# A change to a kernel

A Trainium2 kernel in raw Bass. Each change is traced through the code before it is run; then its result is given, and at the end why.

## The inputs

From the reference program:

~~~python
D_MODEL = 1024
BATCH = 1
SEQ = 256
DEPTH = 2
CHUNK = 64
Q_BLOCK = 128
HEAD_DIM = 64
D_MIX = D_MODEL
A_HEADS = 6
A_LEFT_CHUNKS = 8
A_REL_MAX = 128
A_NUM_REL = CHUNK + A_REL_MAX
B_HEADS = 5
IDX_HEADS = 8
IDX_DIM = 32
TOPK_MAX = 256
C_HEADS = 5
C_Q_RANK = 384
C_KV_RANK = 256
C_NOPE = 64
C_ROPE = 32
C_V = 64
D_FF = 2816
ROPE_THETA = 10000.0
EPS = 1e-6
NEG = -1e30
A_W = A_HEADS * HEAD_DIM
B_W = B_HEADS * HEAD_DIM
C_W = C_HEADS * C_V
IN_SIZES = (A_W, A_W, A_W, B_W, B_W, B_W, IDX_HEADS * IDX_DIM, IDX_DIM, IDX_HEADS,
            C_Q_RANK, C_KV_RANK, C_ROPE)
D_IN = 3 * A_W + 3 * B_W + IDX_HEADS * IDX_DIM + IDX_DIM + IDX_HEADS + C_Q_RANK + C_KV_RANK + C_ROPE
DEPTH_2 = 1
CTX_LEN = 256
GRID_W = 64
ML_WIDTH = D_MODEL // 2
ML_HEADS = 4
ML_HEAD_DIM = ML_WIDTH // ML_HEADS
ML_CHUNK = 128
GLA_WIDTH = D_MODEL - ML_WIDTH
GLA_HEADS = 4
GLA_DV = GLA_WIDTH // GLA_HEADS
GLA_KEY_WIDTH = GLA_WIDTH // 2
GLA_DK = GLA_KEY_WIDTH // GLA_HEADS
GLA_RANK = 16
def setup_inputs(seed=0):
    out = dict(first_inputs(seed))
    for name, value in second_inputs(seed + 1).items():
        if name != "x":
            out[name + "_2"] = value
    return out
def setup_inputs(seed=0):
    import zlib
    import numpy as np
    out = dict(_drawn_inputs(seed))
    spreads = {}
    factors = {'a_rel_bias': 3.405,
     'c_q_norm': 8.0,
     'c_kv_norm': 6.835,
     'ffn2_norm': 3.423,
     'b_mod_2': 2.813,
     'norm1_g_2': 7.836,
     'ml_norm_g_2': 64.0,
     'gla_alpha_b_2': 7.131,
     'gla_norm_g_2': 21.65,
     'norm2_g_2': 52.08,
     'norm_f_g_2': 8.463,
     'ml_conv_w_2': 6.406}
    for name, (base, spread) in spreads.items():
        noise = np.random.default_rng([zlib.crc32(name.encode()), seed]).standard_normal(out[name].shape)
        drawn = base * np.exp(spread * noise) if base else spread * noise
        out[name] = jnp.asarray(drawn.astype(out[name].dtype))
    for name, factor in factors.items():
        out[name] = (out[name] * factor).astype(out[name].dtype)
    return out
~~~

## The kernel

This version passes the check below. Parts that the changes do not touch are left out, as marked.

~~~python
import numpy as np
import concourse.bass as bass
from concourse import mybir
from contextlib import ExitStack
F32 = mybir.dt.float32
U32 = mybir.dt.uint32
F32R = mybir.dt.float32r
ALU = mybir.AluOpType
ACT = mybir.ActivationFunctionType
AX = mybir.AxisListType
NEG = -1e30
LOW = -3e38
EPS = 1e-6
# ... lines 14 to 18 left out
        self.sem, self.n, self.k = sem, 0, 0
    def up(self):
        self.n += 1
        return self.sem, 1
    def last(self):
        return self.sem, self.n
    def next(self):
        self.k += 1
        return self.sem, self.k
# ... lines 28 to 30 left out
    def up(self):
        self.n += 16
        return self.sem, 16
    def next(self):
        self.k += 16
        return self.sem, self.k
# ... lines 37 to 53 left out
        self.stage, self.freed, self.after = stage, freed, after
def build(nc, A, out):
    ctx = ExitStack()
    with ctx:
# ... lines 58 to 64 left out
        PB = [BANK_PAIRS[i // 2][:, i % 2 * 512:(i % 2 + 1) * 512] for i in range(8)]
        NS, SLOT, BIGN = 5, 2240, 18468
        with (nc.sbuf_tensor("RAW", [128, NS * SLOT], F32) as RAW, nc.sbuf_tensor("HTF", [128, 8192], F32) as HTF,
              nc.sbuf_tensor("BIG", [128, BIGN], F32) as BIG, nc.sbuf_tensor("HIF", [128, NS * SLOT], F32) as HIF):
# ... lines 69 to 80 left out
        MODC = sb("MODC", 128, 64)
        SM = sb("SM", 128, 256)
        ONES = sb("ONES", 128, 128)
# ... lines 84 to 86 left out
        v_step, s_step = sig("v_step"), sig("s_step")
# ... lines 88 to 92 left out
        MEM = [(RAW, HIGH, LOWS, i * SLOT, i * SLOT) for i in range(NS)] + \
# ... lines 94 to 96 left out
        first_high, first_low = sig("first_high"), sig("first_low")
# ... lines 98 to 102 left out
        out_done, bank_full, query_done = sig("out_done"), sig("bank_full"), sig("query_done")
        TILES, tenant = [], [None] * NX
        def plan(src, shape, freed, after, split=True, stage=None, slots=NS):
# ... lines 106 to 111 left out
            raw, high, low, a, c = MEM[i]
# ... lines 113 to 179 left out
        SECOND = plan_second()
# ... lines 181 to 196 left out
        made = {"high": 0, "low": 0}
        def highs(e, t):
            highs_upto(e, FAR_HIGH[t.n])
        def highs_upto(e, n):
            while made["high"] < n:
                u = TILES[made["high"]]
                made["high"] += 1
                if u.split:
                    e.wait_ge(slot_in[u.slot].sem, 16 * u.visit)
                    e.activation(u.h, u.raw, ACT.Copy).then_inc(*high_done.up())
        def lows(e, t):
            lows_upto(e, FAR_LOW[t.n])
        def lows_upto(e, n):
            while made["low"] < n:
                u = TILES[made["low"]]
                made["low"] += 1
# ... lines 213 to 215 left out
        def high_piece(e, t, x):
            q = slice(4 * x, 4 * x + 4)
            made["high"] = t.n + 1
# ... lines 219 to 222 left out
            e.activation(t.h[:, q, :], t.raw[:, q, :], ACT.Copy).then_inc(*(high_done if x else first_high).up())
        def low_piece(e, t, x):
            q = slice(4 * x, 4 * x + 4)
            made["low"] = t.n + 1
# ... lines 227 to 230 left out
            e.tensor_tensor(t.l[:, q, :], t.raw[:, q, :], t.h[:, q, :].bitcast(F32),
                            ALU.subtract).then_inc(*(low_done if x else first_low).up())
        def tile_ready(e, t):
# ... lines 234 to 240 stand in the diff
            e.tensor_tensor(t.l[:, q, :], t.raw[:, q, :], t.h[:, q, :].bitcast(F32),
                            ALU.subtract).then_inc(*(low_done if x else first_low).up())
        def mm3(e, o, ls, rs, first=0, end=None):
# ... lines 244 to 278 left out
        def setup_tensor(e):
            e.wait_ge(ones_done.sem, 1)
            for _ in range(8):
                e.matmul(PB[4][:, 0:128], ONES[:, :], ONES[:, :], start=True, stop=True)
            e.wait_ge(ident_in.sem, 16)
        def setup_vector(e):
            e.memset(ONES[:, :], 1.0).then_inc(*ones_done.up())
# ... lines 286 to 289 left out
        sq_done, ms_done, rs_done = sig("sq_done"), sig("ms_done"), sig("rs_done")
        hn_v, hn_s = sig("hn_v"), sig("hn_s")
        sqrt_tried = sig("sqrt_tried")
        turned, ht_high, ht_low, ht_shift = sig("turned"), sig("ht_high"), sig("ht_low"), sig("ht_shift")
# ... lines 294 to 302 stand in the diff
        def squares_pieces(e, pieces, hn):
            for b, lo, hi, arrived in pieces:
                e.wait_ge(*arrived)
                e.activation(hn[:, b, lo:hi], X[:, b, lo:hi], ACT.Square, scale=1.0 / 32,
                             accum_out=SQ[:, 2 * b + (lo > 0):2 * b + (lo > 0) + 1]).then_inc(*sq_done.up())
        def sqrt_scalar(e, dst):
            e.wait_ge(*ms_done.next())
            e.activation(dst, dst, ACT.Sqrt).then_inc(*rs_done.up())
        counted = {"sq": 0}
        def rstd_vector(e, pieces):
# ... lines 313 to 315 left out
            e.scalar_tensor_tensor(RSTD, parts[:, 0, :], EPS, parts[:, 1, :], ALU.add, ALU.add).then_inc(*v_step.up())
            e.wait_ge(*v_step.last())
            e.reciprocal(RSTD, RSTD).then_inc(*ms_done.up())
        def rstd_of(e, views, n, dst, junk):
            for i, v in enumerate(views):
                x = e.tensor_tensor_reduce(out=junk[:, i * n:(i + 1) * n], in0=v, in1=v, scale=1.0, scalar=0.0,
                                           op0=ALU.mult, op1=ALU.add, accum_out=dst[:, i:i + 1])
            x.then_inc(*v_step.up())
            e.wait_ge(*v_step.last())
            e.tensor_scalar(dst, dst, 1.0 / n, EPS, ALU.mult, ALU.add).then_inc(*v_step.up())
            e.wait_ge(*v_step.last())
            e.reciprocal(dst, dst).then_inc(*ms_done.up())
        def normed_vector(e, pieces, hn):
            rstd_vector(e, pieces)
            e.wait_ge(*rs_done.next())
# ... lines 331 to 333 left out
        def normed_scalar(e, pieces, ready, x_before, hn, halves=0):
# ... lines 335 to 337 left out
            e.wait_ge(*rs_done.last())
            for j in range(4):
                q = slice(j * 256, (j + 1) * 256)
                e.activation(hn[:, 0, q], X[:, 0, q], ACT.Copy, scale=RSTD[:, 0:1]).then_inc(*hn_s.up())
# ... lines 342 to 368 left out
        def turn_scalar(e, gain, banks, arriving=None):
            turn_count["s"] += 1
            for kc in range(8):
                e.wait_ge(turned.sem, 8 * (turn_count["s"] - 1) + kc + 1)
                hd, _, ps = turned_views(kc, banks)
                e.activation(hd, ps, ACT.Copy, scale=1.0 if gain is None else gain(kc)).then_inc(*ht_high.up())
# ... lines 375 to 398 left out
        def turn_shifted_scalar(e, name):
            turn_count["s"] += 1
            for kc in range(8):
                e.wait_ge(*ht_shift.next())
                e.activation(HTH[:, kc, 0:256], HTF[:, 4096 + kc * 512:4096 + kc * 512 + 256],
                             ACT.Copy).then_inc(*ht_high.up())
# ... lines 405 to 450 left out
        def first_down(e, x):
# ... lines 452 to 456 left out
            e.tensor_tensor(t.l[:, x, :], t.raw[:, x, :], t.h[:, x, :].bitcast(F32),
                            ALU.subtract).then_inc(*(low_done if x else first_low).up())
# ... lines 459 to 467 left out
        def ffn_tensor(e, i):
            base = 22 * i
            context = i == 3
# ... lines 471 to 479 left out
            def down(f):
                w, c = FFN[i]["down"][f // 2], f % 3
                if (i, f) == (0, 0):
                    e.wait_ge(first_low.sem, 3)
# ... lines 484 to 497 left out
            for f in range(22):
# ... lines 499 to 503 left out
                if f == 0 and i == 0:
# ... lines 505 to 507 left out
                    for x in range(2):
                        e.wait_ge(*(low_done if x else first_low).at(1))
# ... lines 510 to 515 left out
                    e.wait_ge(first_low.sem, 2)
# ... lines 517 to 548 left out
        def ffn_vector(e, i):
# ... lines 550 to 552 left out
            context = i == 3
# ... lines 554 to 571 left out
            def modulation(t, n, w):
                if w == 0:
                    e.wait_ge(slot_in[t.slot].sem, 16 * t.visit)
                for h in range(2):
                    c, rows = 48 * w + 2 * n + h, t.raw[:, h, :]
                    x = e.tensor_tensor_reduce(out=F_HN[:, h, :] if n < 8 and w == 0 else rows, in0=rows, in1=CROW[w],
                                               scale=1.0, scalar=0.0, op0=ALU.mult, op1=ALU.add,
                                               accum_out=MODC[:, c:c + 1])
# ... lines 580 to 648 left out
        def ffn_scalar(e, i):
# ... lines 650 to 652 left out
            context = i == 3
# ... lines 654 to 697 left out
        bias_in, bias_masked = arrival("bias_in"), sig("bias_masked")
# ... lines 699 to 731 left out
        SHIFT, EXPSUM, RECIP = (SM[:, x:x + 2 * n].rearrange("p (a b) -> p a b", b=2)
# ... lines 733 to 760 left out
        PAIRS = []
# ... lines 762 to 1155 left out
        def hybrid_scalar(e, l):
# ... lines 1157 to 1162 left out
            for what, *a in ORDER:
                if what == "prod":
# ... lines 1165 to 1174 left out
                    e.activation(H[:, b, j * 280:(j + 1) * 280], prod_bank(n), ACT.Copy,
                                 scale=RSTD[:, b:b + 1]).then_inc(*win_read.up())
# ... lines 1177 to 1197 left out
                elif what == "score":
# ... lines 1199 to 1206 left out
                    for b in range(2):
                        x = e.activation(P_EXP[:, i % 2, PART[b]], score_bank(i)[:, PART[b]], ACT.Exp,
                                         scale=1.0 if PAIRS[i][2] is None else -1.0, bias=SHIFT[:, i % 2, b:b + 1], accum_out=EXPSUM[:, i % 4, b:b + 1])
# ... lines 1210 to 1251 left out
        bank_read_v, bank_read_s = sig("bank_read_v"), sig("bank_read_s")
# ... lines 1253 to 1256 left out
        MO = reg(2, 512)
# ... lines 1258 to 1262 left out
        AT_K = reg.at
        KTOK = reg(4, 512)
        VA = reg(4, 4, 129)
        GV, GR, GQ, GK = reg(4, 512), reg(2, 512), reg(2, 256), reg(2, 512)
# ... lines 1267 to 1293 left out
        HM = CTXF[:, 0:4, :]
        HMV = HM.rearrange("p (b q) n -> p b q n", q=2)
# ... lines 1296 to 1357 left out
        def read_of(name):
            _, engine, *_, nth, _ = USES[USE[name]]
            return (bank_read_v if engine == "V" else bank_read_s).at(nth)
# ... lines 1361 to 1394 left out
        HEADS_BEFORE, OT_BEFORE, MASKED_BEFORE = 28, 16, 2
        hm_done, mask_done = sig("hm_done"), sig("mask_done")
# ... lines 1397 to 1596 left out
        def mixer_vector(e):
# ... lines 1598 to 1703 left out
            def outputs_divided(n):
# ... lines 1705 to 1720 left out
                x.then_inc(*hm_done.up())
# ... lines 1722 to 1728 left out
            e.wait_ge(*read_of("VC0"))
            e.wait_ge(*read_of("VC1"))
            e.tensor_tensor(GT, GATES[:, :, 0:16], GB.unsqueeze(1).broadcast_to([128, 4, 16]), ALU.add).then_inc(*v_step.up())
# ... lines 1732 to 1787 left out
            for f in range(2):
                bv = BB[:, 1, f, :].rearrange("p (c t) -> p c t", t=64)
                lv = LA[:, 1, f, :].rearrange("p (c t) -> p c t", t=64)
                context = slice(256, 512)
# ... lines 1792 to 1806 left out
            e.wait_ge(*read_of("VD1"))
# ... lines 1808 to 1810 left out
            e.wait_ge(*read_of("GK0"))
# ... lines 1812 to 1865 left out
        def mixer_scalar(e):
# ... lines 1867 to 1871 left out
            def silu(dst, h):
                e.wait_ge(*conv_done.next())
                e.activation(dst[:, h, :], dst[:, h, :], ACT.Silu).then_inc(*conv_silu.up())
# ... lines 1875 to 1884 left out
            def own_keys(n):
                for p in range(2):
# ... lines 1887 to 1889 left out
                    e.activation(PS1[:, 2 * p:2 * p + 2, :].rearrange("p h t -> p (h t)"), PB[4 + p][:, 0:258],
                                 ACT.Copy).then_inc(*intra_read.up())
# ... lines 1892 to 1895 left out
            e.wait_ge(*read_of("LA11"))
            e.activation(BB, LA, ACT.Abs).then_inc(*s_step.up())
            e.wait_ge(*s_step.last())
            e.activation(BB, BB, ACT.Exp, scale=-1.0).then_inc(*s_step.up())
# ... lines 1900 to 1902 left out
            e.activation(LF_, LF_, ACT.Exp, scale=-1.0).then_inc(*s_step.up())
            e.wait_ge(*s_step.last())
            e.activation(BB, BB, ACT.Ln, bias=ONES[:, 0:1]).then_inc(*fn_out.up())
            e.activation(LF_, LF_, ACT.Ln, bias=ONES[0:8, 0:1]).then_inc(*fn_out.up())
# ... lines 1907 to 1924 left out
            def decay_powers(d):
# ... lines 1926 to 1931 left out
                e.activation(QQ[d], DIFF, ACT.Exp, scale=1.0 / 16).then_inc(*s_step.up())
                e.wait_ge(*s_step.last())
                e.activation(KK[d], DIFF, ACT.Exp, scale=-1.0 / 16)
                e.activation(QE[d], BB[:, d, :, 0:256], ACT.Exp, scale=1.0 / 16).then_inc(*gla_exp.up())
# ... lines 1936 to 1955 left out
            e.activation(IDENTR, IDENT, ACT.Copy)
            for d in range(2):
                for x in range(2):
                    y = e.activation(MASKR[d][:, x, :].rearrange("p (i t) -> p i t", i=2),
                                     MASK[:, d, :].unsqueeze(1).broadcast_to([128, 2, 128]), ACT.Copy)
# ... lines 1961 to 1972 left out
            own_keys(1)
            evacuate(e, "S", "GR10")
            own_keys(2)
# ... lines 1976 to 1981 stand in the diff
        copy_full, copy_s, copy_v = sig("copy_full"), sig("copy_s"), sig("copy_v")
        pair_full, pair_done = sig("pair_full"), sig("pair_done")
        add_full, carried, carry_read = sig("add_full"), sig("carried"), sig("carry_read")
        keep = Region(BIG, AT_A, AT_A + 3084 + 5120)
        KST = [keep(4, 256)]
        keep.at += 8
        KST.append(keep(4, 256))
        AT_PLACE = keep(4, 512)
        AT = [[shaped(AT_PLACE[:, 2 * d + b, :], (4, 128)) for b in range(2)] for d in range(2)]
        SS = [[keep(2, 128) for n in range(4)] for d in range(2)]
        CHUNKS = [[4, 5, 6, 7, 0, 1, 2, 3], [7, 6, 5, 4, 3, 2, 1, 0]]
        squares, oo_done, gated = sig("squares"), sig("oo_done"), sig("hg_done")
        MOD_ROWS = nc.dram_tensor("mod_rows", (2, 1024), F32, kind="Internal").ap()
        OO = BIG[:, AT_K + 2048:AT_K + 4096].rearrange("p (b n) -> p b n", b=2)
        R8 = SM[:, 224:240]
        TT = BIG[:, BIGN - 2048:BIGN - 1024]
        assert TT.shape[1] == 1024 and BIGN - 2048 == AT_K + 2048 + 2064 + 2048 + 1024
        def outputs_of(h, b):
            return PB[6 + h][:, b * 256:(b + 1) * 256]
# ... lines 2001 to 2004 left out
        def gla_tensor(e):
# ... lines 2006 to 2010 left out
            for d in (1, 0):
                if d == 0:
                    e.wait_ge(*read_of("GR10"))
                    e.wait_ge(*read_of("GR11"))
                    e.wait_ge(hm_done.sem, 4)
                for g in (1, 0):
# ... lines 2017 to 2019 left out
                    x.then_inc(*copy_full.up())
            def pairs(b):
                s = slice(b * 128, (b + 1) * 128)
                for d in range(2):
                    for f in range(2):
                        for h in range(2):
                            r = slice(64 * h, 64 * h + 64)
                            y = e.matmul(PB[4 + h][:, (2 * d + f) * 128:(2 * d + f + 1) * 128], KK[d][r, f, s], QQ[d][r, f, s],
                                         start=True, stop=True)
# ... lines 2029 to 2039 stand in the diff
                        for h in range(2):
                            k, v = f * 128 + 64 * h, f * 256 + 128 * h
                            y = e.matmul(PB[2 * d + 1][64 * h:64 * h + 64, f * 128:(f + 1) * 128], KST[d][:, b, k:k + 64],
                                         GV[:, b, v:v + 128], start=b == 2, stop=b == 3)
                y.then_inc(*add_full.up())
            def add(n):
                for f in range(2):
                    for d in range(2):
                        b, x = CHUNKS[d][n] // 2, CHUNKS[d][n] % 2
                        for h in range(2):
                            r, k, v = slice(64 * x, 64 * x + 64), f * 128 + 64 * h, f * 256 + 128 * h
                            y = e.matmul(state_bank(d, n)[64 * h:64 * h + 64, f * 128:(f + 1) * 128], KST[d][r, b, k:k + 64],
                                         GV[r, b, v:v + 128], start=True, stop=True)
                        if f == 1:
                            y.then_inc(*add_full.up())
            def carry(n):
                for d in range(2):
# ... lines 2057 to 2062 left out
                    for f in range(2):
                        for h in range(2):
                            r, c = slice(64 * h, 64 * h + 64), (2 * b + f) * 128
                            y = e.matmul(PB[6 + h][64 * x:64 * x + 64, c:c + 128], QE[d][r, f, ch * 64:(ch + 1) * 64],
                                         SS[d][n - 4][r, f, :], start=False,
# ... lines 2068 to 2096 stand in the diff
                    gm = GM[:, d, :].unsqueeze(1).broadcast_to([128, 2, 128])
                    av = [AT[d][b].rearrange("p (f x) t -> p f x t", x=2)[:, :, x, :] for x in range(2)]
                    for x in range(2):
                        pv = PB[4 + x][:, d * 256:(d + 1) * 256].rearrange("p (h t) -> p h t", h=2)
                        y = e.copy_predicated(av[x], gm.bitcast(U32), pv)
                y.then_inc(*pair_done.up())
            def update(n):
                for d in range(2):
# ... lines 2105 to 2108 left out
                    else:
                        e.wait_ge(carried.sem, 2 * (n - 4) + d + 1)
                    for f in range(2):
# ... lines 2112 to 2155 stand in the diff
            e.tensor_scalar(r, r, 1.0 / 128, EPS, ALU.mult, ALU.add).then_inc(*v_step.up())
            e.wait_ge(*v_step.last())
            e.reciprocal(r, r).then_inc(*ms_done.up())
        TURN_MIX = (4, 5, 1, 3)
        def mix_turn(e):
            e.wait_ge(*oo_done.next())
            for kc in range(4):
                if kc == 0:
                    e.wait_ge(pair_done.sem, 2)
                elif kc == 2:
                    e.wait_ge(carried.sem, 6)
                for b in range(2):
                    last = e.transpose(PB[TURN_MIX[kc]][:, b * 128:b * 128 + 128], OO[:, b, kc * 128:(kc + 1) * 128], IDENT)
                last.then_inc(*turned.up())
        def mix_turn_scalar(e):
            for kc in range(4):
                e.wait_ge(turned.sem, 8 * turn_count["s"] + kc + 1)
                hd, _, ps = turned_views(kc, TURN_MIX)
                e.activation(hd, ps, ACT.Copy, scale=mixed_gain(kc)).then_inc(*ht_high.up())
# ... lines 2175 to 2191 left out
        OG = [[OO[:, b, 512:1024].rearrange("p (f h n) -> p f h n", f=2, h=2)[:, :, h, :] for h in range(2)] for b in range(2)]
        GRG = [[GR[:, b, :].rearrange("p (f h n) -> p f h n", f=2, h=2)[:, :, h, :] for h in range(2)] for b in range(2)]
        def mix_out_vector(e):
            def gate(b):
                for h in (1, 0):
                    if h == 0:
                        e.wait_ge(squares.sem, 2 + 2 * b)
# ... lines 2199 to 2230 stand in the diff
            lower(1)
            for j in range(1, 4):
                mix_update(e, 0, j)
            first_norm_vector(e)
# ... lines 2235 to 2245 stand in the diff
                    if 4 * b + k > 1:
                        e.wait_ge(ot_low.sem, OT_BEFORE + 4 * b + k - 1)
                    e.activation(HTH[:, 4 + k, b * 128:(b + 1) * 128], turned_of(b, k), ACT.Copy,
                                 scale=mixed_gain(4 + k)).then_inc(*ot_high.up())
# ... lines 2250 to 2258 stand in the diff
                w = SECOND["out"][j]
                return mm3(e, mix_bank(b, j), turned_halves(slice(b * 128, (b + 1) * 128)),
                           weight_halves(w, slice(0, 256)), first, end)
            def gla_turn(b):
                e.wait_ge(oo_done.sem, 2 + b)
                for k in range(4):
                    last = e.transpose(turned_of(b, k), OO[:, b, 512 + k * 128:640 + k * 128], IDENT)
# ... lines 2266 to 2296 stand in the diff
        def mix_second(e, j):
            mm3(e, mix_bank(1, j), turned_halves(slice(128, 256)),
                weight_halves(SECOND["out"][j], slice(0, 256))).then_inc(*out_done.up())
# ... lines 2300 to 2312 left out
        own = Region(BIG, 0, 1024)
        WK, CD, OH = own(2, 256), own(2, 16, 16), reg(4, 16, 16)
# ... lines 2315 to 2331 left out
        assert [t.slot for t in SECOND["wq"]] == [4, SECOND["out"][0].slot]
# ... lines 2333 to 2369 left out
        for i, before in freed[:258]:
# ... lines 2371 to 2374 left out
        assert HALF_0 not in PLACE_OF[250:258]
# ... lines 2376 to 2386 left out
        def peer_tensor(e):
# ... lines 2388 to 2422 left out
            def turned_back(b):
# ... lines 2424 to 2427 left out
                x.then_inc(*copy_full.up())
# ... lines 2429 to 2456 left out
            for g, (p, j) in enumerate(GATHERS):
# ... lines 2458 to 2470 left out
                if g == GAIN_AT:
                    e.wait_ge(gain_in.sem, 32)
                    for h in range(2):
                        x = e.matmul(PB[4 + h][:, :], ONES[0:1, :], FNG_ROW[:, h * 512:(h + 1) * 512], start=True, stop=True)
# ... lines 2475 to 2481 stand in the diff
                    if g == 254:
                        e.wait_ge(row_in[PLACE_OF[v]].sem, 16 * VISIT[v])
                    else:
# ... lines 2485 to 2496 left out
        def rstd_of_block(e, b, n):
# ... lines 2498 to 2500 left out
            e.scalar_tensor_tensor(r, SQ[:, 2 * b:2 * b + 1], EPS, SQ[:, 2 * b + 1:2 * b + 2], ALU.add,
                                   ALU.add).then_inc(*v_step.up())
            e.wait_ge(*v_step.last())
            e.reciprocal(r, r).then_inc(*ms_done.up())
        def first_norm_vector(e):
            rstd_of_block(e, 0, 2)
            e.wait_ge(*rs_done.next())
# ... lines 2508 to 2510 left out
        def peer_vector(e):
# ... lines 2512 to 2536 left out
            def selection_alone(b, h, n):
                i = h % 2
                rows_ = [128, 2, 16, 16]
                own = slice(2 * i, 2 * i + 2)
# ... lines 2541 to 2585 left out
            def gates(p, which):
                b, own = p // 4, heads_of(p, which)
# ... lines 2588 to 2591 left out
            def piece():
# ... lines 2593 to 2598 left out
                if kind == "norm":
                    own = heads_of(p, first)
# ... lines 2601 to 2603 left out
                    e.tensor_reduce(SM[:, 0:n], gw, AX.X, ALU.add).then_inc(*v_step.up())
                    e.wait_ge(*v_step.last())
                    e.reciprocal(SM[:, 8:8 + n], SM[:, 0:n]).then_inc(*v_step.up())
# ... lines 2607 to 2641 left out
            def gated(b, h, src, sem):
# ... lines 2643 to 2646 left out
            def block_sum(b):
# ... lines 2648 to 2671 left out
                for h in range(2):
                    e.wait_ge(row_mixed.sem, 128)
                    e.wait_ge(*v_step.last())
                    gated(b, h, PB[4 * b + h][:, :], sum_done)
            def block_out(b):
                d = SM[:, 16 + 2 * b:17 + 2 * b]
                counted["sq"] += 2
                e.wait_ge(sq_done.sem, counted["sq"])
                e.scalar_tensor_tensor(d, d, EPS, SM[:, 17 + 2 * b:18 + 2 * b], ALU.add, ALU.add).then_inc(*v_step.up())
                e.wait_ge(*v_step.last())
                if b:
                    counted["sq"] += 1
                    e.wait_ge(sq_done.sem, counted["sq"])
                    e.tensor_tensor(d, d, SM[:, 20:21], ALU.add).then_inc(*v_step.up())
# ... lines 2686 to 2692 stand in the diff
                    e.scalar_tensor_tensor(X[:, b, q], X[:, b, q], d, FNG[:, q], ALU.mult, ALU.mult).then_inc(*y_done.up())
            def in_turn(x):
                x.then_inc(*v_step.up())
                e.wait_ge(*v_step.last())
            def decoded(lo, n, places, shift, mask):
                rows_ = [128, 2, n, places]
                own, bi = slice(lo, lo + n), BI[:, 0, lo:lo + n].bitcast(U32)
                oh = OH[:, 0:2, lo:lo + n, 0:places]
                e.tensor_scalar(I1[:, 0, 0, own].bitcast(U32), bi, shift, None, ALU.logical_shift_right)
                in_turn(e.tensor_scalar(I1[:, 1, 0, own].bitcast(U32), bi, mask, None, ALU.bitwise_and))
                in_turn(e.tensor_copy(I1F[:, 0:2, own], I1[:, :, 0, own].bitcast(U32)))
                in_turn(e.tensor_tensor(oh, I1F[:, 0:2, own].unsqueeze(3).broadcast_to(rows_),
                                        IO16[:, 0:places].unsqueeze(1).unsqueeze(1).broadcast_to(rows_), ALU.is_equal))
                in_turn(e.tensor_tensor(oh, oh, TIF[:, :, 0, 0:places].unsqueeze(2).broadcast_to(rows_), ALU.mult))
                in_turn(e.tensor_reduce(ID[:, 0:2, own], oh, AX.X, ALU.add))
                own = slice(max(lo, 1), lo + n)
                e.scalar_tensor_tensor(IDX[:, 0, own], ID[:, 0, own], 128.0, ID[:, 1, own], ALU.mult,
# ... lines 2710 to 2747 left out
            for g, (p, j) in enumerate(GATHERS):
                b, c = p // 4, 32 * (p % 4) + j
                if g % 128 == 0:
                    e.wait_ge(copy_full.sem, 5 + b)
                e.wait_ge(row_in[PLACE_OF[g]].sem, 16 * VISIT[g])
                u = PLACES[PLACE_OF[g]][:, 0:1024]
                e.tensor_tensor_reduce(out=u, in0=u, in1=H2[b], scale=1.0, scalar=0.0,
                                       op0=ALU.mult, op1=ALU.add, accum_out=AV[:, b, c:c + 1]).then_inc(*dot_done.up())
# ... lines 2756 to 2765 left out
        def peer_scalar(e):
            def squares_of(b, lo, hi, n):
                e.wait_ge(x_done.sem, X_MIX + n)
                e.activation(HN[b][:, lo // 256:hi // 256, :], X[:, b, lo:hi].rearrange("p (i n) -> p i n", n=256), ACT.Square,
                             scale=1.0 / 32, accum_out=SQ[:, 2 * b + (lo > 0):2 * b + (lo > 0) + 1]).then_inc(*sq_done.up())
# ... lines 2771 to 2773 left out
            def score(u):
                j, b = UNITS[u]
                if u == 0:
                    for x in range(2):
                        e.wait_ge(*score_full.next())
                        e.activation(SC[:, 0, x, :], PB[6 + x][:, 0:128], ACT.Copy).then_inc(*score_read.up())
# ... lines 2780 to 2783 left out
                e.activation(SC[:, j, :, :], shaped(score_bank_of(u)[:, 0:256], (2, 128)), ACT.Copy).then_inc(*score_read.up())
            def query_copy(u):
                if u == 0:
                    for c in range(2):
                        e.wait_ge(query_done.sem, c + 1)
                        e.activation(QP[:, 0, c, 0:128], PB[c][:, 0:128], ACT.Copy).then_inc(*query_read.up())
# ... lines 2790 to 2794 left out
                e.activation(QP[:, u % 2, :, 0:128], src, ACT.Copy).then_inc(*query_read.up())
# ... lines 2796 to 2804 left out
            e.wait_ge(*rs_done.last())
            for i in (0, 2):
                e.activation(HN[0][:, i, :], X[:, 0, i * 256:(i + 1) * 256], ACT.Copy,
                             scale=RSTD[:, 0:1]).then_inc(*hn_s.up())
# ... lines 2809 to 2815 left out
            def second_norm(g):
# ... lines 2817 to 2820 left out
                if g == NORMED_AT:
                    sqrt_scalar(e, RSTD[:, 1:2])
                    e.wait_ge(*rs_done.last())
                    for i in range(4):
                        e.activation(HN[1][:, i, :], X[:, 1, i * 256:(i + 1) * 256], ACT.Copy,
                                     scale=RSTD[:, 1:2]).then_inc(*hn_s.up())
# ... lines 2827 to 2832 left out
            for batch in BATCHES:
# ... lines 2834 to 2844 left out
                for x, g in enumerate(batch):
                    if g > 3:
                        e.wait_ge(row_mixed.sem, g - 3)
                    e.activation(DIAG[:, g % 4, :], IDENT, ACT.Copy, scale=AV[:, b, c + x:c + x + 1]).then_inc(*diagonal.up())
# ... lines 2849 to 2851 left out
                for g in batch:
# ... lines 2853 to 2859 left out
                    if g == GAIN_AT:
                        e.wait_ge(copy_full.sem, 7)
                        e.activation(FNG, BANK_PAIRS[2][:, :], ACT.Copy).then_inc(*copy_s.up())
                    for b in range(2):
                        if g == SUM_AT[b]:
                            sqrt_ready(e)
                            parts = ((512, 1024, 19), (0, 256, 18), (256, 512, 20)) if b else ((0, 512, 16), (512, 1024, 17))
                            for lo, hi, at in parts:
                                e.wait_ge(*sum_done.next())
                                e.activation(SQUARES[:, lo:hi], X[:, b, lo:hi], ACT.Square, scale=1.0 / 32,
                                             accum_out=SM[:, at:at + 1]).then_inc(*sq_done.up())
                            sqrt_scalar(e, SM[:, 16 + 2 * b:17 + 2 * b])
                            if b:
                                e.wait_ge(last_y_done.sem, 2)
                                e.wait_ge(*rs_done.last())
                                e.activation(X[:, 1, 512:1024], LAST_Y, ACT.Copy, scale=SM[:, 18:19]).then_inc(*copy_s.up())
        def peer_gpsimd(e):
# ... lines 2877 to 2900 left out
            for h in (1, 0):
                e.wait_ge(row_mixed.sem, USED_BY[v][1] if h else freed[258][1][1])
                e.indirect_dma_start(out=PLACES[PLACE_OF[v]][:, 1024 + h * 512:1536 + h * 512], out_offset=None,
                                     in_=A["c_experts"].rearrange("n (t w) -> (n t) w", t=4),
                                     in_offset=bass.IndirectOffsetOnAxis(ap=LAST_IDX[:, 4 + h:5 + h], axis=0)
# ... lines 2906 to 2912 stand in the diff
            def load(upto):
                nonlocal loaded
                while loaded < upto:
# ... lines 2916 to 2969 left out
            load(SECOND["wq"][0].n + 1)
# ... lines 2971 to 2978 left out
            load(SECOND["wq"][1].n + 1)
            load_query(7)
            e.wait_ge(score_full.sem, 17)
            e.dma_start(FNG_ROW, A["norm_f_g_2"]).then_inc(*gain_in.up())
# ... lines 2983 to 2989 stand in the diff
            e.wait_ge(out_sem.sem, 64)
        def tensor(e):
            setup_tensor(e)
# ... lines 2993 to 3084 left out
def tensors(nc, inputs):
# ... lines 3086 to 3094 left out
    own = [(1024, 1256), (2048, 2064), (3600, 3632), (1256, 1536), (512, 1024), (2064, 2576), (0, 512), (3088, 3344),
# ... lines 3096 to 3119 left out
~~~

## The check

Each version is built for the chip and then run in the instruction-level simulator with its race detector on. The run must end, and the outputs must be finite and agree with the reference within bounds. A version can fail by a data race, a semaphore race, a deadlock, NaN or inf, wrong values, a read of memory that it has not written, or a refusal by the build. The simulator fills memory that was never written with NaN and refuses most reads of bytes that still belong to an earlier tile.

## Change 1, to the kernel above

~~~diff
--- before.py
+++ after.py
@@ -234,7 +234,7 @@
             e.wait_ge(low_done.sem, t.splits)
         def low_half(e, t, x):
             q = slice(4 * x, 4 * x + 4)
-            assert made["low"] == t.n
+            assert made["low"] == t.n or x == 0
             if x:
                 made["low"] += 1
             e.wait_ge(high_done.sem, t.splits)
@@ -294,9 +294,9 @@
         SQ, RSTD = SM[:, 64:68], SM[:, 68:70]
         PIECES_FFN = [(0, 0, 512, 1), (1, 0, 512, 2), (0, 512, 1024, 3), (1, 512, 1024, 4)]
         PIECES_FINAL = [(0, 0, 512, 1), (0, 512, 1024, 1), (1, 0, 512, 2), (1, 512, 1024, 2)]
-        def sqrt_ready(e):
+        def sqrt_ready(e, function=ACT.Sqrt):
             e.wait_ge(*sqrt_tried.last())
-            e.activation(SM[0:1, 70:71], ONES[0:1, 0:1], ACT.Sqrt).then_inc(*sqrt_tried.up())
+            e.activation(SM[0:1, 70:71], ONES[0:1, 0:1], function).then_inc(*sqrt_tried.up())
         def squares_scalar(e, pieces, ready, x_before, hn):
             sqrt_ready(e)
             squares_pieces(e, [(b, lo, hi, ready.at(x_before + n)) for b, lo, hi, n in pieces], hn)
@@ -1976,6 +1976,7 @@
             decayed(3)
             highs_upto(e, SECOND["out"][2].n + 1)
             own_keys(3)
+            sqrt_ready(e, ACT.Sigmoid)
             evacuate(e, "S", "GR11")
         N_USES = len(USES)
         N_READ_V = sum(u[1] == "V" for u in USES)
@@ -2029,11 +2030,11 @@
                             if d == 1 and f == 1:
                                 y.then_inc(*pair_full.up())
             def own(b):
-                for d in range(2):
-                    for m in range(4):
-                        c = (2 * b + m // 2) * 128
-                        e.matmul(PB[6 + m % 2][:, c:c + 128], AT[d][b][:, m, :], GV[:, b, m * 128:(m + 1) * 128],
-                                 start=False, stop=False)
+                e.wait_ge(bias_masked.sem, MASKED_BEFORE + 3 + b)
+                for m in range(4):
+                    c = (2 * b + m // 2) * 128
+                    e.matmul(PB[6 + m % 2][:, c:c + 128], AT[0][b][:, m, :], GV[:, b, m * 128:(m + 1) * 128],
+                             start=False, stop=False)
             def context(d):
                 for f in range(2):
                     for b in (2, 3):
@@ -2068,29 +2069,30 @@
                                          stop=n == 7 and f == 1)
                     y.then_inc(*carry_read.up())
             pairs(0)
-            for d in (1, 0):
-                e.wait_ge(copy_s.sem, 2 - d)
-                context(d)
+            e.wait_ge(copy_s.sem, 1)
+            context(1)
             e.wait_ge(copy_v.sem, 2)
+            context(0)
+            e.wait_ge(copy_v.sem, 3)
             add(4)
             e.wait_ge(pair_done.sem, 1)
-            own(0)
             pairs(1)
             e.wait_ge(carried.sem, 2)
             add(5)
             carry(4)
+            own(0)
             e.wait_ge(carried.sem, 4)
             add(6)
             carry(5)
-            e.wait_ge(pair_done.sem, 2)
             own(1)
             mix_turn(e)
             carry(6)
             carry(7)
         def gla_vector(e):
-            for d in (1, 0):
-                e.wait_ge(copy_full.sem, 2 * (2 - d))
-                e.tensor_copy(KST[d][:, 0:2, :].rearrange("p b t -> p (b t)"), PB[2 * d][:, :]).then_inc(*copy_v.up())
+            for n, d, x in ((2, 1, 0), (3, 0, 1), (4, 0, 0)):
+                e.wait_ge(copy_full.sem, n)
+                e.tensor_copy(KST[d][:, 2 * x:2 * x + 2, :].rearrange("p b t -> p (b t)"),
+                              PB[2 * d + x][:, :]).then_inc(*copy_v.up())
             def masked(b):
                 e.wait_ge(pair_full.sem, 2 * b + 2)
                 for d in range(2):
@@ -2112,44 +2114,51 @@
                         y = e.scalar_tensor_tensor(SS[d][n - 3][:, f, :], SS[d][n - 4][:, f, :],
                                                    EBE[:, d, f, ch:ch + 1], bank[:, f * 128:(f + 1) * 128], ALU.mult, ALU.add)
                     y.then_inc(*carried.up())
-            e.wait_ge(*gated.next())
-            e.tensor_tensor(OO[:, :, 0:512].rearrange("p b (q n) -> p b q n", q=2), HMV,
-                            MO.rearrange("p b (q n) -> p b q n", q=2), ALU.mult)
             e.wait_ge(bias_masked.sem, MASKED_BEFORE + 1)
             masked(0)
             e.wait_ge(*squares.next())
             mean_squares(e, TT, R8[:, 0:8])
-            low_half(e, SECOND["out"][2], 0)
+            rs_done.next()
             update(4)
             masked(1)
-            e.wait_ge(*rs_done.next())
-            for b in range(2):
-                ov = OO[:, b, 0:512].rearrange("p (h t) -> p h t", h=4)
-                x = e.tensor_tensor(ov, ov, R8[:, b * 4:b * 4 + 4].unsqueeze(2).broadcast_to([128, 4, 128]), ALU.mult)
-            x.then_inc(*oo_done.up())
             update(5)
             update(6)
+            low_half(e, SECOND["out"][2], 0)
             mix_turn_vector(e)
         def gla_scalar(e):
             e.wait_ge(bank_read_v.sem, N_READ_V)
             e.activation(MO, MO, ACT.Sigmoid).then_inc(*gated.up())
-            for d in (1, 0):
-                e.wait_ge(copy_full.sem, 2 * (1 - d) + 1)
-                e.activation(KST[d][:, 2:4, :].rearrange("p b t -> p (b t)"), PB[2 * d + 1][:, :],
-                             ACT.Copy).then_inc(*copy_s.up())
+            e.wait_ge(copy_full.sem, 1)
+            e.activation(KST[1][:, 2:4, :].rearrange("p b t -> p (b t)"), PB[3][:, :], ACT.Copy).then_inc(*copy_s.up())
+            e.wait_ge(*read_of("GR11"))
+            e.activation(GR, GR, ACT.Silu).then_inc(*gated.up())
+            e.wait_ge(hm_done.sem, 4)
             e.activation(TT.rearrange("p (b q n) -> p b q n", b=2, q=2), HMV, ACT.Square).then_inc(*squares.up())
             for d in (1, 0):
                 e.wait_ge(add_full.sem, 2 - d)
                 e.activation(SS[d][0].rearrange("p f t -> p (f t)"), PB[2 * d + 1][:, 0:256], ACT.Copy).then_inc(*carried.up())
             sqrt_ready(e)
             sqrt_scalar(e, R8[:, 0:8])
-            e.activation(GR, GR, ACT.Silu).then_inc(*gated.up())
+            e.wait_ge(*rs_done.last())
+            e.wait_ge(bias_masked.sem, MASKED_BEFORE + 2)
+            for b in range(2):
+                for h in range(4):
+                    ov = OO[:, b, h * 128:(h + 1) * 128]
+                    x = e.activation(ov, ov, ACT.Copy, scale=R8[:, b * 4 + h:b * 4 + h + 1])
+            x.then_inc(*oo_done.up())
             highs_upto(e, SECOND["out"][3].n + 1)
-            sqrt_ready(e)
             mix_turn_scalar(e)
         def gla_gpsimd(e):
             e.wait_ge(intra_full.sem, 8)
             e.memset(AT_PLACE, 0.0).then_inc(*bias_masked.up())
+            e.wait_ge(gated.sem, 1)
+            e.wait_ge(hm_done.sem, 4)
+            e.tensor_tensor(OO[:, :, 0:512].rearrange("p b (q n) -> p b q n", q=2), HMV,
+                            MO.rearrange("p b (q n) -> p b q n", q=2), ALU.mult).then_inc(*bias_masked.up())
+            for b in range(2):
+                both = [AT[d][b].rearrange("p m t -> p (m t)") for d in range(2)]
+                e.wait_ge(pair_done.sem, b + 1)
+                e.tensor_tensor(both[0], both[0], both[1], ALU.add).then_inc(*bias_masked.up())
         def mean_squares(e, src, r):
             e.tensor_reduce(r, src.rearrange("p (m t) -> p m t", t=128), AX.X, ALU.add).then_inc(*v_step.up())
             e.wait_ge(*v_step.last())
@@ -2199,32 +2208,27 @@
                     e.tensor_tensor(OG[b][h], outputs_of(h, b).rearrange("p (f n) -> p f n", f=2), GRG[b][h],
                                     ALU.mult).then_inc(*pair_done.up())
             def means(b):
+                r = R8[:, 8 + 4 * b:12 + 4 * b]
                 e.wait_ge(squares.sem, 3 + 2 * b)
-                mean_squares(e, TT[:, b * 512:(b + 1) * 512], R8[:, 8 + 4 * b:12 + 4 * b])
-            def scale(b):
-                e.wait_ge(*rs_done.next())
-                e.wait_ge(pair_done.sem, 2 * b + 4)
-                for h in range(2):
-                    rv = R8[:, 8 + 4 * b + 2 * h:10 + 4 * b + 2 * h]
-                    x = e.tensor_tensor(OG[b][h], OG[b][h], rv.unsqueeze(2).broadcast_to([128, 2, 128]), ALU.mult)
-                x.then_inc(*oo_done.up())
+                e.tensor_scalar(r, r, 1.0 / 128, EPS, ALU.mult, ALU.add).then_inc(*v_step.up())
+                e.wait_ge(*v_step.last())
+                e.reciprocal(r, r).then_inc(*ms_done.up())
+                rs_done.next()
             def lower(b):
                 for k in range(4):
                     s = slice(b * 128, (b + 1) * 128)
                     e.wait_ge(ot_high.sem, OT_BEFORE + 4 * b + k + 1)
                     e.scalar_tensor_tensor(HTL[:, 4 + k, s], turned_of(b, k), mixed_gain(4 + k),
                                            HTH[:, 4 + k, s].bitcast(F32), ALU.mult, ALU.subtract).then_inc(*ot_low.up())
-            e.wait_ge(*gated.next())
+            e.wait_ge(gated.sem, 2)
             e.wait_ge(carry_read.sem, 8)
             gate(0)
-            low_half(e, SECOND["out"][2], 1)
             means(0)
             low_half(e, SECOND["out"][3], 0)
-            scale(0)
+            low_half(e, SECOND["out"][2], 1)
             gate(1)
+            lower(0)
             means(1)
-            lower(0)
-            scale(1)
             low_half(e, SECOND["out"][3], 1)
             e.wait_ge(mixer_in.sem, 192)
             mix_update(e, 0, 0)
@@ -2235,11 +2239,22 @@
             mix_update(e, 1, 0)
         def mix_out_scalar(e):
             def square(b):
-                t = TT[:, b * 512:(b + 1) * 512].rearrange("p (h n) -> p h n", h=2)
                 for h in range(2):
                     if h or b:
                         e.wait_ge(pair_done.sem, 2 * b + 2 + h)
-                    e.activation(t[:, h, :], outputs_of(h, b), ACT.Square).then_inc(*squares.up())
+                    for f in range(2):
+                        m = 4 * b + 2 * h + f
+                        x = e.activation(TT[:, m * 128:(m + 1) * 128], outputs_of(h, b)[:, f * 128:(f + 1) * 128], ACT.Square,
+                                         accum_out=R8[:, 8 + m:9 + m])
+                    x.then_inc(*squares.up())
+            def scale(b):
+                e.wait_ge(*rs_done.last())
+                e.wait_ge(pair_done.sem, 2 * b + 4)
+                for h in range(2):
+                    for f in range(2):
+                        og, m = OG[b][h][:, f, :], 8 + 4 * b + 2 * h + f
+                        x = e.activation(og, og, ACT.Copy, scale=R8[:, m:m + 1])
+                x.then_inc(*oo_done.up())
             def raise_(b):
                 e.wait_ge(heads_turned.sem, HEADS_BEFORE + b + 1)
                 for k in range(4):
@@ -2250,9 +2265,11 @@
             e.wait_ge(carry_read.sem, 8)
             square(0)
             sqrt_scalar(e, R8[:, 8:12])
+            scale(0)
             square(1)
             raise_(0)
             sqrt_scalar(e, R8[:, 12:16])
+            scale(1)
             raise_(1)
         def mix_out_tensor(e):
             def part(b, j, first, end):
@@ -2266,31 +2283,30 @@
                 last.then_inc(*heads_turned.up())
             e.wait_ge(carried.sem, 8)
             for j in range(4):
-                if j < 3:
+                if j < 2:
                     tile_ready(e, SECOND["out"][j])
                 else:
-                    e.wait_ge(first_low.sem, 6)
+                    e.wait_ge(first_low.sem, 3 + j)
                 if j == 0:
                     for k in range(4):
                         e.wait_ge(ht_low.sem, 8 * turn_count["p"] + k + 1)
                         part(0, j, k, k + 1)
-                elif j < 3:
+                else:
+                    if j == 3:
+                        gla_turn(0)
                     part(0, j, 0, 4)
-                else:
-                    part(0, j, 0, 2)
-                    gla_turn(0)
-                    part(0, j, 2, 4)
             for j in range(4):
                 if j == 0:
                     for k in range(4, 8):
                         e.wait_ge(ot_low.sem, OT_BEFORE + k - 3)
                         x = part(0, j, k, k + 1)
                     x.then_inc(*out_done.up())
-                    gla_turn(1)
                 else:
-                    if j == 3:
+                    if j > 1:
                         tile_ready(e, SECOND["out"][j])
                     part(0, j, 4, 8).then_inc(*out_done.up())
+                    if j == 1:
+                        gla_turn(1)
             e.wait_ge(ot_low.sem, OT_BEFORE + 8)
             e.wait_ge(x_done.sem, X_MIX + 3)
             mix_second(e, 0)
@@ -2475,7 +2491,7 @@
                     x.then_inc(*copy_full.up())
                 b = p // 4
                 if g == 128:
-                    e.wait_ge(copy_s.sem, 3)
+                    e.wait_ge(copy_s.sem, 2)
                 e.wait_ge(*diagonal.next())
                 if g in LAST_V:
                     v = LAST_V[g]
@@ -2686,7 +2702,7 @@
                     e.wait_ge(*v_step.last())
                 e.reciprocal(d, d).then_inc(*ms_done.up())
                 e.wait_ge(*rs_done.next())
-                e.wait_ge(copy_s.sem, 3)
+                e.wait_ge(copy_s.sem, 2)
                 e.wait_ge(*sum_done.last())
                 for h in range(2 - b):
                     q = slice(h * 512, (h + 1) * 512)
@@ -2906,7 +2922,7 @@
                                      ).then_inc(*row_in[PLACE_OF[v] if h else HALF_0].up())
             e.wait_ge(dot_done.sem, 256)
             e.wait_ge(sum_done.sem, 3)
-            e.wait_ge(copy_s.sem, 3)
+            e.wait_ge(copy_s.sem, 2)
             e.tensor_tensor(LAST_Y[:, 256:512], X[:, 1, 768:1024], FNG[:, 768:1024], ALU.mult).then_inc(*last_y_done.up())
         def sync(e):
             loaded = 1
@@ -2983,7 +2999,7 @@
             for i in range(4):
                 b, q = i // 2, slice(i % 2 * 512, (i % 2 + 1) * 512)
                 if i == 3:
-                    e.wait_ge(copy_s.sem, 4)
+                    e.wait_ge(copy_s.sem, 3)
                 else:
                     e.wait_ge(y_done.sem, i + 1)
                 e.dma_start(out[0, b * 128:(b + 1) * 128, q], X[:, b, q]).then_inc(*out_sem.up())
~~~

### Trace

1. Hunks in order.
- `low_half`: assert relaxed for `x == 0`.
- `sqrt_ready` takes a function; `mixer_scalar` gains a Sigmoid one (SM column 70, `sqrt_tried`).
- `own(b)`: four matmuls on `AT[0][b]`, waits `bias_masked` (banks 6, 7).
- `gla_tensor`: changed waits on `copy_s`, `copy_v`; `own(0)` moves.
- `gla_vector`: three KST copies; loses the OO product and OO scaling; `low_half(out[2], 0)` moves; bare `rs_done.next()`.
- `gla_scalar`: one KST copy, Silu earlier, new `hm_done` wait, OO scaling.
- `gla_gpsimd`: OO product and two AT sums, three `bias_masked` increments.
- `mix_out_*`: sums of squares by `accum_out` into R8[8:16], scaling on ScalarE, new order of low halves and turns, `first_low` waits.
- Peer and sync: `copy_s` 3, 3, 3, 4 become 2, 2, 2, 3.

2. Does the renumbered `copy_s` fit? It now has one increment in `gla_scalar`, one at FNG (2), one at the last X copy (3). The renumbered users are FNG waits at 2 and the final store at 3. Each printed constant drops by one. Closed.

3. KST copies. `copy_full` rises in the order d=1 g=1, d=1 g=0, d=0 g=1, d=0 g=0, so banks 3, 2, 1, 0 are counts 1 to 4. ScalarE takes bank 3 at 1. The vector triples (2,1,0), (3,0,1), (4,0,0) give banks 2, 1, 0. `context(1)` reads `KST[1][:, 2:4]` and overwrites bank 3 after `copy_s` 1. `context(0)` reads `KST[0][:, 2:4]` and overwrites bank 1 after `copy_v` 2, the second vector copy. `add(4)` reads blocks 0 (d=0, chunk 0) and 1 (d=1, chunk 3) after `copy_v` 3. All covered.
Could the vector write of `KST[0][:, 2:4]` hit an older ScalarE use of those bytes? Count 3 follows the tensor wait on `read_of("GR11")`, the last evacuation in `mixer_scalar`, and the Trainium skill calls the ScalarE queue strict FIFO. Closed.

4. The OO product on GpSimd. Operands are HM (CTXF), MO and OO, all SBUF, so the skill's PSUM ban for GpSimd is not touched. OO starts at AT_K+2048, on top of VA (2064 words after KTOK's 2048). Are VA's readers done? The product waits `hm_done` 4. The last division follows the last head output in PSUM, and the skill says matmuls complete in program order, so earlier VA matmuls are complete. MO is ready by `gated` 1, which also follows all vector reads through `bank_read_v`. The product raises `bias_masked` to M+2 (M = `MASKED_BEFORE`, memset M+1). Scaling on ScalarE waits M+2 and `rs_done.last()`; then `oo_done` becomes 1, which `mix_turn` takes. Closed.

5. TT in `gla_scalar`. TT covers AT_K+7184 onwards: GQ and the first half of GK. The old wait was `copy_full` 3, now 1 plus GR11 plus `hm_done` 4. Is a reader of GQ/GK still open? Tensor transposes from `mixer_tensor` precede `copy_full` 1 on the in-order array. The copies at counts 2 and 3 may still be open, but they fill KST from keys whose lines are left out; the old code already left count 4 of the same loop open beside this write. The left-out `mixer_vector` lines could hold a later reader; none is printed. A small residue remains.

6. AT sums. Each GpSimd sum waits `pair_done` b+1, after the masked copies for b, and raises M+3, M+4. `own(b)` waits M+3+b. `both[0] += both[1]` makes one product equal to the former two, since both used the same GV and output columns. The memset preceded the masked copies through M+1. No other writer of `AT[0][b]` follows. The sums are SBUF to SBUF, and consecutive Pool instructions do not read one another's output on another core's partitions.

7. Does placing `own(0)` after `carry(4)` spoil the sum in banks 6, 7? Both use `start=False`. By the skill such a matmul adds where the bit is set and overwrites where it is clear, so order among them does not alter the sum. `carry(7)` is still last. The old order already ran `carry(4)` (d=1, chunk 3, b=1) before `own(1)`. Closed.

8. Cycle check in the gla part. Vector: three copies, `masked(0)`, squares, mean, `update(4)`, `masked(1)`, `update(5)`, `update(6)`. Tensor: `pairs(0)`, contexts, `add(4)`, `pairs(1)`, `add(5)`, `carry(4)`, `own(0)`, `add(6)`, `carry(5)`, `own(1)`, `mix_turn`. `own(0)` needs `pair_done` 1 and the product, neither needing later tensor work. `own(1)` needs `masked(1)`, which needs `update(4)`, fed by `add(4)`, and `pairs(1)`. ScalarE needs `add_full` 1 and 2, `ms_done`, then M+2. No cycle.
`low_half(out[2], 0)` no longer follows the OO product on one queue. If its low slot overlapped HM or MO, is it ordered? `update(6)` consumes `add(6)`, after `own(0)` and thus M+3, after the product. Closed.

9. `rs_done` counts. The bare `next()` calls keep k level: one for R8[0:8], two in `means`; ScalarE waits on its own `last()`. `first_norm_vector` then waits for its own count.

10. Squares. m = 4b+2h+f goes to column 8+m, and `scale(b)` reads the same m for `OG[b][h][:, f, :]`. `squares` is 1, then 2, 3 for b=0 and 4, 5 for b=1; `means` waits 3 and 5. TT is only junk now; its old vector reader finished before `ms_done`, which the earlier `sqrt_scalar` waited for.
Banks 6, 7: `gate(0)` h=1 makes `pair_done` 3, ScalarE then reads bank 7; `gate(0)` h=0 waits `squares` 2, so bank 6 is free. `gate(1)` h=1 comes after `means(0)` (squares 3). `square(1)` h=0 waits 4, `gate(1)` h=0 waits squares 4, `square(1)` h=1 waits 5. Same-bank readers never overlap. `scale(b)` waits `pair_done` 4, then 6, after both gates.

11. Low halves. The order is (2,0), (3,0), (2,1), (3,1). Asserts: (3,0) passes by `x == 0`; (2,1) finds `made` = out[2].n; (3,1) finds out[3].n. `first_low` is 5 for (2,0) and 6 for (3,0), matching `3 + j`. The first loop uses pieces 0 to 3 only. Each low half waits `high_done` at `t.splits`, so the high half is there. The second loop calls `tile_ready` for j = 2, 3.

12. Turns. `gla_turn(0)` formerly sat inside the open group of (0,3), so its banks were separate from that group's; moving it earlier is milder. `gla_turn(1)` comes after `out_done` of j=1, and still after `ot_low` OT+4. Cycle check: `raise_(0)` needs `gla_turn(0)`, which needs `scale(0)`; vector `lower(0)` needs `raise_(0)`; then `means(1)`, ScalarE sqrt, `scale(1)`, `gla_turn(1)`, `raise_(1)`, `lower(1)`. `raise_(0)` needs `ot_low` from `lower(0)`, interleaved. Tensor j=0 needs `lower(0)` only. No cycle.

13. Tables: Sigmoid reads ONES and writes the unread SM[0:1, 70:71]; Silu in place on GR follows GR11 and all vector reads; `gate` waits `gated` 2. Copy with a [P,1] scale is already a used form.

14. Weighing: no certain fault. The riskiest new access is the GpSimd write of OO over VA, closed by `e.wait_ge(hm_done.sem, 4)`; next is the TT write under the weaker wait, resting partly on left-out lines. The forecast is a pass.

Verdict before the run: it passes the check (chance of passing: 80 in 100).

### Result

The version passed the check. It also gave the right result on a Trainium2 chip.

## Why change 1 passed

A near version failed with a data race:

~~~text
RaceCondition: Single-core race (core 0)
READ(BIG) without proper synchronization with prior op WRITE(BIG) which is Activation instruction #692, but this READ is only synchronized with Activation instructions through #690.
Prior Instruction I-16429 : ACT Activation wait:S[bank_full]>=45 out=[dt.float32@BIG_set+16164:[[18468, 128], [1, 256]]] in=[dt.float32@PB0_set+512:[[1024, 128], [1, 256]], 0, 1, 0] func=ActivationFunctionType.Copy  update:S[bank_read_s]++1
Current Instruction I-16434 : ACT Activation out=[dt.float32@BIG_set+15396:[[18468, 128], [1, 1024]]] in=[dt.float32@BIG_set+15396:[[18468, 128], [1, 1024]], 0, 1, 0] func=ActivationFunctionType.Silu  update:S[hg_done]++1
~~~

From that version to this one:

~~~diff
--- before.py
+++ after.py
@@ -2131,4 +2131,5 @@
             e.wait_ge(copy_full.sem, 1)
             e.activation(KST[1][:, 2:4, :].rearrange("p b t -> p (b t)"), PB[3][:, :], ACT.Copy).then_inc(*copy_s.up())
+            e.wait_ge(*read_of("GR11"))
             e.activation(GR, GR, ACT.Silu).then_inc(*gated.up())
             e.wait_ge(hm_done.sem, 4)
@@ -2240,4 +2241,6 @@
             def square(b):
                 for h in range(2):
+                    if h or b:
+                        e.wait_ge(pair_done.sem, 2 * b + 2 + h)
                     for f in range(2):
                         m = 4 * b + 2 * h + f
~~~

The place most easily broken is the Silu that moves forward in `gla_scalar`. It reads all of GR in place, while the last quarter of GR comes from `evacuate(e, "S", "GR11")`, also on ScalarE.

In the kernel before the change, Silu stood after a wait for `copy_full` 3. `gla_tensor` gives that increment only after `e.wait_ge(*read_of("GR11"))` in its `d == 0` branch. In the new place only `copy_full` 1 comes before Silu, and the tensor queue gives that one before it reaches the `d == 0` wait. The added `e.wait_ge(*read_of("GR11"))` therefore carries the order.

The near version lacks that line, and its message names the pair. It also lacks the `pair_done` wait in `square`, which orders reads of PSUM banks 6 and 7; the message, about BIG, does not concern that wait. The writer fills `BIG_set+16164`, 256 words, from PB0+512 and increments `bank_read_s`. Silu reads 1024 words from 15396, and 15396 + 768 = 16164, which is GR[1, 256:512]. ScalarE was synchronized only through #690, and the writer is #692.

The rule behind the message: a read of an earlier write on the same engine needs a completion wait or an explicit drain. The Trainium skill supports it in its VectorE page, where a ScalarE accumulator output used as the next op's `scale` was read stale without a semaphore. The near version on a chip: not run.

The trace in hindsight. The forecast was right. Step 13 decided the real risk in few words: "Silu in place on GR follows GR11". It did not say that the old cover was `copy_full` 3, nor that `copy_full` 1 would not be enough; step 14 ranked the OO write over VA as riskiest instead. Step 5 rested partly on left-out lines of `mixer_vector` and on the unprinted sources of the KST transposes; step 4 took the last head outputs' order with the divisions from left-out lines. The pass on simulator and chip shows no failure from the doubt about the TT write in those runs. The recounts of `copy_s`, `squares`, `pair_done` and `first_low` agree with the code.

To carry over. When an in-place activation moves earlier on its queue, find which wait covered the same engine's last write to its buffer, and check that the wait now in front of it is raised after that write completes.
